# A change to a kernel

A Trainium2 kernel in raw Bass. Each change is traced through the code before it is run; then its result is given, and at the end why.

## The inputs

From the reference program:

~~~python
D_MODEL = 1024
BATCH = 1
SEQ = 512
DEPTH = 1
CHUNK = 64
N_META = 16
SB_HEADS = 4
SB_HEAD_DIM = 64
SB_WIDTH = SB_HEADS * SB_HEAD_DIM
SSM_WIDTH = D_MODEL // 2
SSM_GROUP = 16
SSM_GROUPS = SSM_WIDTH // SSM_GROUP
SSM_STATE = 64
FFN_DIM = ((8 * D_MODEL // 3 + 127) // 128) * 128
CONV_WIDTH = 3
Q_BLOCK = 128
N_BRANCH = 2
IN_WIDTH = 3 * SB_WIDTH + SSM_WIDTH + N_BRANCH * D_MODEL
RMS_EPS = 1e-6
DT_MIN = 1e-3
DT_MAX = 1e-1
A_RE_MAX = -1e-4
kernel_name = "hybrid_stickbreak_s5_convffn"
_drawn_inputs = setup_inputs
def setup_inputs(seed: int = 0) -> dict:
    key = jax.random.key(seed)
    ks = jax.random.split(key, 24)
    f32 = jnp.float32
    nrm = lambda k, shape, s: (jax.random.normal(k, shape, f32) * s).astype(f32)
    n_idx = jnp.arange(SSM_STATE, dtype=f32)
    log_step = jax.random.uniform(ks[8], (DEPTH, SSM_GROUPS), f32,
                                  math.log(DT_MIN), math.log(DT_MAX))
    return {
        "x": nrm(ks[0], (BATCH, SEQ, D_MODEL), 1.0),
        "meta_tokens": nrm(ks[1], (N_META, D_MODEL), 1.0),
        "norm1_g": 1.0 + nrm(ks[2], (DEPTH, D_MODEL), 0.01),
        "w_in": nrm(ks[3], (DEPTH, D_MODEL, IN_WIDTH), D_MODEL ** -0.5),
        "q_norm_g": 1.0 + nrm(ks[4], (DEPTH, SB_HEAD_DIM), 0.01),
        "k_norm_g": 1.0 + nrm(ks[5], (DEPTH, SB_HEAD_DIM), 0.01),
        "ssm_a_re": -0.5 * (1.0 + nrm(ks[6], (DEPTH, SSM_GROUPS, SSM_STATE), 0.01)),
        "ssm_a_im": math.pi * n_idx + nrm(ks[7], (DEPTH, SSM_GROUPS, SSM_STATE), 0.01),
        "ssm_log_step": log_step,
        "ssm_b_re": nrm(ks[9], (DEPTH, SSM_GROUPS, SSM_STATE, SSM_GROUP), (2 * SSM_GROUP) ** -0.5),
        "ssm_b_im": nrm(ks[10], (DEPTH, SSM_GROUPS, SSM_STATE, SSM_GROUP), (2 * SSM_GROUP) ** -0.5),
        "ssm_c_re": nrm(ks[11], (DEPTH, SSM_GROUPS, SSM_GROUP, SSM_STATE), (2 * SSM_STATE) ** -0.5),
        "ssm_c_im": nrm(ks[12], (DEPTH, SSM_GROUPS, SSM_GROUP, SSM_STATE), (2 * SSM_STATE) ** -0.5),
        "ssm_d": nrm(ks[13], (DEPTH, SSM_GROUPS, SSM_GROUP), 1.0),
        "w_glu": nrm(ks[14], (DEPTH, SSM_WIDTH, SSM_WIDTH), SSM_WIDTH ** -0.5),
        "b_glu": nrm(ks[15], (DEPTH, SSM_WIDTH), 0.01),
        "w_attn_proj": nrm(ks[16], (DEPTH, SB_WIDTH, D_MODEL), SB_WIDTH ** -0.5),
        "w_ssm_proj": nrm(ks[17], (DEPTH, SSM_WIDTH, D_MODEL), SSM_WIDTH ** -0.5),
        "w_o": nrm(ks[18], (DEPTH, D_MODEL, D_MODEL), D_MODEL ** -0.5),
        "norm2_g": 1.0 + nrm(ks[19], (DEPTH, D_MODEL), 0.01),
        "w_up": nrm(ks[20], (DEPTH, D_MODEL, 2 * FFN_DIM), D_MODEL ** -0.5),
        "conv_w": nrm(ks[21], (DEPTH, CONV_WIDTH, 2 * FFN_DIM), CONV_WIDTH ** -0.5),
        "conv_b": nrm(ks[22], (DEPTH, 2 * FFN_DIM), 0.01),
        "w_down": nrm(ks[23], (DEPTH, FFN_DIM, D_MODEL), FFN_DIM ** -0.5),
    }
def setup_inputs(seed=0):
    import zlib
    import numpy as np
    out = dict(_drawn_inputs(seed))
    spreads = {}
    factors = {'norm1_g': 8.0,
     'q_norm_g': 8.0,
     'k_norm_g': 8.0,
     'ssm_a_re': 64.0,
     'ssm_a_im': 40.408,
     'ssm_log_step': 40.328,
     'ssm_b_re': 57.776,
     'ssm_b_im': 57.92,
     'ssm_c_re': 57.32,
     'ssm_c_im': 57.576,
     'b_glu': 58.151,
     'norm2_g': 31.598,
     'conv_b': 32.596}
    for name, (base, spread) in spreads.items():
        noise = np.random.default_rng([zlib.crc32(name.encode()), seed]).standard_normal(out[name].shape)
        drawn = base * np.exp(spread * noise) if base else spread * noise
        out[name] = __import__('jax').numpy.asarray(drawn.astype(out[name].dtype))
    for name, factor in factors.items():
        out[name] = (out[name] * factor).astype(out[name].dtype)
    return out
~~~

## The kernel

This version passes the check below. Parts that the changes do not touch are left out, as marked.

~~~python
from contextlib import ExitStack
import concourse.bass as bass
from concourse import mybir
F32 = mybir.dt.float32
F32R = mybir.dt.float32r
BF16 = mybir.dt.bfloat16
ALU = mybir.AluOpType
ACT = mybir.ActivationFunctionType
P = 128
D = 1024
SEQ = 512
META = 16
L = META + SEQ
LATE0 = 12
LL = L - LATE0
HL, HLL = L // 2, LL // 2
KD = D // P
# ... lines 18 to 20 left out
GROUPS, GH, ST = 32, 16, 64
KS = SW // P
PAIRS = GROUPS // 2
FFN = 2816
KF = FFN // P
EPS = 1e-6
NXT = SEQ // P
COL_A = META + 2 * P
XPARTS = ((0, COL_A), (COL_A, L))
T8 = 8
NC = L // T8
RP = PAIRS // 4
ROUNDS = 4
# ... lines 34 to 44 left out
STK_DMAS = 4
# ... lines 46 to 48 left out
U_SSM, U_K, U_Q, U_V, U_GATE, U_GLU, U_LAST, U_PROJ, U_WO, U_UP, U_DOWN, U_END = \
    0, 4, 6, 8, 10, 25, 27, 28, 36, 44, 88, 104
U_PLAIN = 2
# ... lines 52 to 70 left out
STEPS = {0: [("angle", 0)], 1: [("angle", 1)], 2: [("columns", 0), ("angle", 2)],
# ... lines 72 to 76 left out
         12: [("prep", 2), ("turn_v", 1)] + [("scale", i) for i in range(4)], 13: [("readout", 1), ("state", 2)],
         14: [("prep", 3), ("turn_v", 2)], 15: [("readout", 2), ("state", 3), ("head", 0)],
         16: [("head", 1), ("readout", 3)],
         17: [("scores", 0)], 18: [("suffix", 0)], 19: [("values", 0), ("scores", 1)],
         20: [("suffix", 1)], 21: [("values", 1), ("scores", 2), ("gelu", 0)],
         22: [("suffix", 2)], 23: [("values", 2), ("scores", 3), ("gelu", 1)],
# ... lines 83 to 89 stand in the diff
         15: [("toep", 3)], 16: [("y_write", 2)], 18: [("y_write", 3)], 19: [("y_read", 0)]}
WO_FIRST = (6, 3)
# ... lines 92 to 95 left out
ROW_ARE, ROW_AIM, ROW_STEP, ROW_SKIP = 0, 32, 64, 96
# ... lines 97 to 100 left out
    return GATE_ORDER[unit - U_GATE if unit < U_GLU else unit - U_GATE - 2]
def is_gate(unit):
# ... lines 103 to 109 stand in the diff
    return max(region[3], other[3]), min(region[4], other[4])
def hybrid_trunk(nc, x, meta_tokens, norm1_g, w_in, q_norm_g, k_norm_g, ssm_a_re, ssm_a_im,
                 ssm_log_step, ssm_b_re, ssm_b_im, ssm_c_re, ssm_c_im, ssm_d, w_glu, b_glu,
                 w_attn_proj, w_ssm_proj, w_o, norm2_g, w_up, conv_w, conv_b, w_down, out):
# ... lines 114 to 120 stand in the diff
            return stack.enter_context(nc.sbuf_tensor(name, shape, dt))
        def sb(name, shape, dt=F32):
            return alloc(ctx, name, shape, dt)
        def sem(name):
            return ctx.enter_context(nc.semaphore(name))
        ps = ctx.enter_context(nc.psum_tensor("ps", [P, 8, 512], F32))
        raw = [sb(f"raw{i}", [P, UT * P]) for i in range(2)]
# ... lines 128 to 133 stand in the diff
        ones = sb("ones", [P, P])
        cols = sb("cols", [P, NCOLS])
        rb = sb("rb", [P, L])
        rt = sb("rt", [P, 4, NXT + 1])
        start = ExitStack()
        xtok = alloc(start, "xtok", [P, NXT + 2, D])
        stack = alloc(start, "stack", [P, 3, P])
        gain = alloc(start, "gain", [KD, P])
# ... lines 142 to 161 left out
        skip_i = alloc(skips, "skip_i", [GH, GROUPS, GH])
# ... lines 163 to 172 left out
        g1 = alloc(mix, "g1", [P, KD])
        early = ExitStack()
        turning = ExitStack()
        uy = alloc(turning, "uy", [P, 2, T8, NC])
# ... lines 177 to 190 left out
        toep = alloc(early, "toep", [P, 2 * RP, P])
        xst = alloc(early, "xst", [P, 2, RP, NC])
        colc = alloc(early, "colc", [P, P])
# ... lines 194 to 200 left out
        lst = alloc(early, "lst", [P, 2])
# ... lines 202 to 245 left out
        unit_done = sem("unit_done")
        drained = sem("drained")
        par_in = sem("par_in")
        stk_in = sem("stk_in")
        bc_in = sem("bc_in")
        x_in = [sem(f"x_in{i}") for i in range(NXT + 1)]
        ones_set = sem("ones_set")
        masks_set = sem("masks_set")
        stack_zero = sem("stack_zero")
        gain_in = sem("gain_in")
        stack_full = sem("stack_full")
        cols_t = sem("cols_t")
        g1_set = sem("g1_set")
        cols_set = sem("cols_set")
        colc_set = sem("colc_set")
        xt_ps = sem("xt_ps")
# ... lines 262 to 281 stand in the diff
        pw_set = sem("pw_set")
        ang_set = sem("ang_set")
# ... lines 284 to 294 left out
        u_out = [sem(f"u_out{i}") for i in range(ROUNDS)]
# ... lines 296 to 372 left out
        def psum2(bank, width, part=slice(0, P)):
            return ps[part, bank:bank + 2, 0:width]
# ... lines 375 to 397 left out
        def map_part(eng, link, r, c, t, n=RP):
            shape = [P, n, T8 + 1, GH]
            t = t[:, 0:n * (T8 + 1) * GH].rearrange("p (r n h) -> p r n h", r=n, h=GH)
            for r0 in range(0, RP, n):
                pr = slice(r * RP + r0, r * RP + r0 + n)
                a = [pw[:, i, :, pr].rearrange("p n r -> p r n").unsqueeze(3).broadcast_to(shape)
                     for i in range(2)]
                b = [ct[:, i, pr, :].unsqueeze(2).broadcast_to(shape) for i in range(2)]
                o = hout[r % HOUTS][:, c, r0:r0 + n]
                link(eng.tensor_tensor(o, a[0], b[c], ALU.mult))
                link(eng.tensor_tensor(t, a[1], b[1 - c], ALU.mult))
                link(eng.tensor_tensor(o, o, t, ALU.subtract if c else ALU.add))
# ... lines 410 to 416 stand in the diff
                count[0] += 1
                ins.then_inc(link, 1)
# ... lines 419 to 429 left out
        def move_taps(eng, r):
# ... lines 431 to 433 left out
            eng.wait_ge(masks_set, 3)
            for j in range(T8):
                p0 = GH * (T8 - 1 - j)
                eng.dma_start(toep[p0:p0 + GH, :, GH * j:P],
                              kern[:, :, 0:P - GH * j]).then_inc(kern_out[r], 16)
        block = ctx.enter_context(nc.Block())
        @block.sync
        def _(sp):
# ... lines 442 to 453 left out
            def source(unit):
# ... lines 455 to 464 left out
                if unit < U_PROJ:
                    c0 = 2 * P * (unit - U_GLU)
                    return halved(w_glu[0].rearrange("(k p) c -> p k c", p=P)[:, :, c0:c0 + 2 * P])
                if unit < U_WO:
                    c0 = P * (unit - U_PROJ)
                    return [w[0].rearrange("(k p) c -> p k c", p=P)[:, :, c0:c0 + P]
                            for w in (w_attn_proj, w_ssm_proj)]
                c0 = P * (unit - U_WO)
# ... lines 473 to 479 left out
            def x_load(i):
                sp.dma_start(xtok[:, i, :], x[0, i * P:(i + 1) * P, :]).then_inc(x_in[i], 16)
            sp.dma_start(xtok[0:META, NXT, :], meta_tokens).then_inc(x_in[NXT], 16)
# ... lines 483 to 501 left out
            for dst, src in rows:
                sp.dma_start(dst, src).then_inc(par_in, 16)
            def u_write(r):
                sp.wait_ge(drained, r + 1)
                sp.dma_start(u_dram[r * P:(r + 1) * P], uy[:, r % 2]).then_inc(u_out[r], 16)
            def u_read(two):
                rounds = slice(2 * two, 2 * two + 2)
                for u in u_out[rounds]:
                    sp.wait_ge(u, 16)
# ... lines 511 to 516 left out
            def toep_move(r):
                move_taps(sp, r)
            def y_write(r):
                sp.wait_ge(yg_set, r + 1)
                sp.dma_start(y_dram[r].rearrange("j h g c -> (j h) (g c)"),
                             yg[:].rearrange("p g c -> p (g c)")).then_inc(y_out[r], 16)
            def y_read(_):
                for r in range(ROUNDS):
                    sp.wait_ge(y_out[r], 16)
                sp.wait_ge(st_set, ROUNDS)
                sp.wait_ge(y_ps, ROUNDS)
                for g in range(2 * RP):
# ... lines 529 to 544 stand in the diff
                    is_k, t, _ = norm_of(i)
                    n, row = (0 if is_k else 4) + 2 * t, NORM_TILE * i
                    sp.dma_start(norm_dram[n:n + 2].rearrange("r b c -> r (b c)"),
                                 row_r[row:row + 2, :]).then_inc(norm_out, 16)
            def norm_read(_):
                sp.wait_ge(norm_out, 64)
                for i in range(4):
                    is_k, t, _ = norm_of(i)
                    w = HL if is_k else HLL
                    for h in range(2):
                        sp.dma_start(halves(sq[i][h * DH:h * DH + DH, 0:2 * w], w),
# ... lines 556 to 562 stand in the diff
                    sp.wait_ge(unit_done, done + 1)
                else:
                    sp.wait_ge(lo_ready, done + 1)
# ... lines 566 to 568 left out
            with sp.Fori(0, KF) as f:
                for part in range(2):
                    sp.wait_ge(lo_ready, f * 2 + (U_UP - 1 + part))
                    load(part, up_source(f, part))
            def store(m, s):
                sp.wait_ge(yt_set, m + 1)
                dst = out[0].rearrange("(t p) c -> p t c", p=P)[:, :, bass.ds(m * P, P)]
                sp.dma_start(dst, yt[s][:]).then_inc(out_done[s], 16)
            def down_load(m):
                for half in range(2):
                    sp.wait_ge(lo_ready, m * 2 + (U_DOWN - 1 + half))
# ... lines 580 to 587 left out
            for c in range(2):
                sp.wait_ge(yt_set, KD + c)
                dst = out[0].rearrange("(t p) c -> p t c", p=P)
                sp.dma_start(dst[:, 2 * c:2 * c + 2, (KD - 1) * P:KD * P], yt[1][:, 2 * c:2 * c + 2])\
                    .then_inc(out_done[1], 16)
            for s in range(2):
                sp.wait_ge(out_done[s], 16 * (KD // 2 + s))
        @block.gpsimd
        def _(pool):
            link = linker(pool, pool_link)
            pool.memset(ones[:], 1.0).then_inc(ones_set, 1)
            pool.memset(stack[:, 0, :], 0.0).then_inc(stack_zero, 1)
# ... lines 600 to 605 left out
            pool.nop().then_inc(masks_set, 1)
            pool.wait_ge(masks_set, 1)
# ... lines 608 to 614 left out
            pool.memset(pw[:, 1, 0, :], 0.0).then_inc(masks_set, 1)
            pool.wait_ge(masks_set, 2)
# ... lines 617 to 630 left out
            def plain_weights(unit):
                pool.wait_ge(raw_in[unit], 32)
                for k in range(KD):
                    o = raw[unit][:, k * P:(k + 1) * P]
                    pool.tensor_scalar(o, o, g1[:, k:k + 1], None, ALU.mult).then_inc(w_scaled, 1)
# ... lines 636 to 672 left out
            def input_map(r):
# ... lines 674 to 677 left out
                for r0 in range(0, RP, n):
                    pr = slice(r * RP + r0, r * RP + r0 + n)
                    cmul(pool, link, both(g_in[r % 2][:, :, r0:r0 + n]),
# ... lines 681 to 683 left out
                         tmp(n, T8, GH))
# ... lines 685 to 689 left out
                    map_part(pool, link, r, c, pt, RP if r < 2 else RP // 2)
                pool.nop().then_inc(h_pool, 1)
# ... lines 692 to 697 stand in the diff
            pool.wait_ge(masks_set, 3)
            small()
# ... lines 700 to 705 left out
            pool.tensor_copy(decay[:, :, 1:NC], sm[:, S_D2, :].unsqueeze(2)
                             .broadcast_to([P, PAIRS, NC - 1])).then_inc(decay_set, 1)
# ... lines 708 to 725 left out
            link(pool.affine_select(out=mask_last[:], in_=mask_last[:], compare_op=ALU.is_ge,
                                    fill=NEG, base=-first, pattern=[[0, META]],
                                    channel_multiplier=1))
            pool.affine_select(out=mask_last[:], in_=mask_last[:], compare_op=ALU.is_gt,
# ... lines 730 to 738 stand in the diff
                    .then_inc(m_sum, 1)
            for m in range(KD):
# ... lines 741 to 743 left out
                else:
                    pool.wait_ge(h_acc, m)
                    pool.tensor_tensor(acc[:], acc[:], sqh[m % 2][:], ALU.add).then_inc(h_acc, 1)
# ... lines 747 to 755 left out
        def _(act):
            link = linker(act, act_link)
            def split(unit, slot, n):
                act.wait_ge(raw_in[slot], (unit - slot) * 16 + 32)
                if not isinstance(unit, int) or unit >= 2:
                    act.wait_ge(unit_done, unit - 1)
# ... lines 762 to 764 left out
            act.dma_start(gain[:], norm1_g[0].rearrange("(m c) -> m c", c=P)).then_inc(gain_in, 16)
            act.dma_start(lst[ROW_STEP:ROW_STEP + PAIRS, :],
                          ssm_log_step[0].rearrange("(r g) -> r g", g=2)).then_inc(stk_in, 16)
            act.wait_ge(stack_zero, 1)
            act.dma_start(stack[ROW_ARE:ROW_ARE + PAIRS, 0, :],
                          ssm_a_re[0].rearrange("(r g) p -> r (g p)", g=2)).then_inc(stk_in, 16)
            act.dma_start(stack[ROW_AIM:ROW_AIM + PAIRS, 0, :],
                          ssm_a_im[0].rearrange("(r g) p -> r (g p)", g=2)).then_inc(stk_in, 16)
            act.dma_start(stack[ROW_SKIP:ROW_SKIP + GROUPS, 0, 0:GH], ssm_d[0])\
                .then_inc(stk_in, 16)
            def token_squares(i, seen):
                act.wait_ge(x_in[i], 16)
                if seen:
# ... lines 778 to 812 stand in the diff
            act.activation(sm[:, S_SINH, :], sm[:, S_TH, :], ACT.Sin, scale=0.5)\
# ... lines 814 to 823 stand in the diff
                w = L if is_k else LL
                act.wait_ge(drained, unit + 1)
                if not is_k:
                    act.activation(sq[i][:, LL:L], qT[:, t, 0:LATE0], ACT.Square)
                act.activation(sq[i][:, 0:w], (kT if is_k else qT)[:, t, 0:w], ACT.Square)\
                    .then_inc(sq_ready, 1)
            def norms(_):
# ... lines 831 to 835 left out
                act.activation(row_r, row_r, ACT.Exp, scale=-0.5).then_inc(rs_a, 1)
# ... lines 837 to 844 left out
            def prep(r):
# ... lines 846 to 850 left out
                if r:
                    act.wait_ge(kern_out[r - 1], 16 * T8)
# ... lines 853 to 860 left out
            def turn_v(i):
                act.wait_ge(v_t, i + 1)
                high, _, src = turned_v(i)
                act.activation(high, src, ACT.Copy).then_inc(vh_set, 1)
# ... lines 865 to 873 left out
            def head(h):
                own, other = halves_of(h)
                if h == 0:
                    act.wait_ge(masks_set, 4)
# ... lines 878 to 880 left out
                act.activation(k2[h % 2][own, :], kT[own, h // 2], ACT.Copy).then_inc(kh_set, 1)
# ... lines 882 to 884 left out
            def scores(h):
# ... lines 886 to 888 left out
                for two in (BANKS[0:2], BANKS[2:4]):
# ... lines 890 to 901 left out
                    for b in two:
                        o = bank_cols(b)
                        act.activation(aw[:, o], aw[:, o], ACT.Ln, bias=1.0).then_inc(z_ln, 1)
# ... lines 905 to 940 left out
            def gelu(i):
                if i == 0:
                    act.wait_ge(y_in, 32 * RP)
                for r in (2 * i, 2 * i + 1):
                    act.activation(gh[:, r].rearrange("p (c j) -> p c j", j=T8),
                                   yT[:, r].rearrange("p j c -> p c j"), ACT.Copy)\
                        .then_inc(gh_set, 1)
            steps = {"square": squares, "norms": norms, "prep": prep, "readout": readout, "turns": turns,
# ... lines 949 to 959 stand in the diff
                                             .rearrange("p (c j) -> p c j", j=T8), ACT.Copy)
                    ins.then_inc(drained, 1)
                elif unit < U_HEADS:
                    if is_gate(unit) and gate_of(unit) == 12:
                        act.wait_ge(normed, 4)
                    act.activation(*unit_tile(unit), ACT.Copy)\
                        .then_inc(gate_raw if is_gate(unit) else drained, 1)
                if is_glu(unit):
                    act.wait_ge(unit_done, unit + 1)
# ... lines 969 to 975 left out
            def glu_hi(unit):
                act.wait_ge(av_ps, HEADS)
                for mm in range(2):
                    m = 2 * (unit - U_GLU) + mm
                    act.wait_ge(glu_val, m + 1)
                    act.activation(sh[:, m], gt[mm][:], ACT.Copy).then_inc(sh_set, 1)
# ... lines 982 to 1004 left out
            def mixed_hi(m):
                act.wait_ge(m_sum, m + 1)
                act.activation(mh[:, m, 0:LL], ma[m % 2][:], ACT.Copy).then_inc(mh_set, 1)
# ... lines 1008 to 1017 left out
            for m in range(KD):
# ... lines 1019 to 1022 left out
                act.activation(xh[:, m, 0:LL], hT[:, m, LATE0:L], ACT.Copy,
                               scale=cols[:, COL_N2 + m:COL_N2 + m + 1]).then_inc(zh_set, 1)
# ... lines 1025 to 1038 left out
            def up(f, s, tiles=KD):
                for part in range(2):
# ... lines 1041 to 1046 left out
                    act.activation(cv[s][:, part], ut[s][:, part, 2:2 + SEQ], ACT.Identity,
                                   bias=cols[:, bass.ds(m + COL_CB, 1)],
                                   scale=cols[:, bass.ds(m + COL_CW, 1)]).then_inc(cv_a, 1)
# ... lines 1050 to 1062 left out
            def turned(m, s, stored):
# ... lines 1064 to 1066 left out
                act.activation(yt[s][:], ps[:, 4 + s, :].rearrange("p (t c) -> p t c", c=P),
                               ACT.Copy).then_inc(yt_set, 1)
# ... lines 1069 to 1081 left out
            for c in range(2):
                act.wait_ge(yt_ps, KD + c)
                act.activation(yt[1][:, 2 * c:2 * c + 2],
                               ps[:, 5 + c, 0:2 * P].rearrange("p (t c) -> p t c", c=P),
                               ACT.Copy).then_inc(yt_set, 1)
        @block.vector
        def _(dve):
# ... lines 1089 to 1094 left out
            def newton(r, v, t, factor=1.0):
                link(dve.scalar_tensor_tensor(t, v, -0.5 * factor, r, ALU.mult, ALU.mult))
                link(dve.tensor_tensor(t, t, r, ALU.mult))
                return dve.scalar_tensor_tensor(r, t, 1.5 * factor, r, ALU.add, ALU.mult)
            def token_squares(i, seen):
                n, col = (P, i + 1) if i < NXT else (META, 0)
                dve.wait_ge(x_in[i], 16)
                if seen:
                    dve.wait_ge(ss_d, seen)
                dve.scalar_tensor_tensor(uy[0:n].rearrange("p k j c -> p (k j c)")[:, 0:D],
                                         xtok[0:n, i, :], 1.0, xtok[0:n, i, :], ALU.mult, ALU.mult,
# ... lines 1106 to 1134 stand in the diff
                link(dve.tensor_tensor(s(o), s(a), s(b), op))
            are = colc[:, ROW_ARE:ROW_ARE + PAIRS]
            aim = colc[:, ROW_AIM:ROW_AIM + PAIRS]
            def angles():
# ... lines 1139 to 1144 left out
                for c in (CW1, CW2, CW3):
                    link(dve.scalar_tensor_tensor(s(S_TH), s(S_N), -c, s(S_TH), ALU.mult, ALU.add))
                dve.tensor_scalar(s(S_TH), s(S_TH), PI_BELOW, -PI_BELOW, ALU.min, ALU.max)\
                   .then_inc(small_v, 1)
            def denominator():
                tt(S_T1, S_LRE, S_LRE, ALU.mult)
# ... lines 1151 to 1188 stand in the diff
                    dve.wait_ge(y_ps, r - HOUTS + 1)
                if r == 0:
                    dve.wait_ge(pw_set, 1)
                    for u in u_out:
                        dve.wait_ge(u, 16)
# ... lines 1194 to 1199 stand in the diff
            def angle(part):
                ang, n = rot[:, 1], rot[:, 0]
                if part == 0:
                    link(dve.tensor_scalar(s(S_PHI), s(S_TH), float(T8), None, ALU.mult))
# ... lines 1204 to 1207 left out
                    dve.wait_ge(masks_set, 3)
# ... lines 1209 to 1222 left out
            def columns(i):
                dve.wait_ge(cols_t, 2 + i)
# ... lines 1225 to 1235 left out
            def norms(_):
                dve.wait_ge(rs_a, 1)
                newton(row_r, row_v, row_t).then_inc(rows_set, 1)
            def scale(i):
                is_k, tile, _ = norm_of(i)
                w = HL if is_k else HLL
                dst = (kT if is_k else qT)[:, tile, 0:2 * w]
# ... lines 1243 to 1381 left out
            def evacuate(unit):
                dve.wait_ge(unit_done, unit + 1)
                dve.tensor_copy(*unit_tile(unit)).then_inc(gate_late, 1)
            steps = {"columns": columns, "out_map": out_map, "angle": angle, "turns": turns,
                     "norms": norms, "scale": scale, "prep": prep, "state": state,
# ... lines 1387 to 1390 left out
                return 6 if U_PROJ <= unit < U_WO else KD
            for unit in range(U_PROJ):
# ... lines 1393 to 1398 stand in the diff
                if is_glu(unit):
                    glu(unit)
# ... lines 1401 to 1406 left out
            for m in range(KD):
# ... lines 1408 to 1412 left out
                dve.wait_ge(unit_done, unit + 1)
# ... lines 1414 to 1422 left out
            def z_lo(m):
                dve.wait_ge(zh_set, m + 1)
                dve.scalar_tensor_tensor(xl[:, m, 0:LL], hT[:, m, LATE0:L],
# ... lines 1426 to 1432 stand in the diff
                dve.tensor_tensor(hT[:, m, LATE0:L], joined(4 + 2 * (m % 2), CUT_LATE),
                                  hT[:, m, LATE0:L], ALU.add).then_inc(h_set, 1)
# ... lines 1435 to 1445 left out
            newton(rb[:, 0:LL], nv[:], sqh[0][:]).then_inc(r2_set, 1)
# ... lines 1447 to 1453 left out
            def up(f, s_, tiles=KD):
                for part in range(2):
                    dve.wait_ge(unit_done, f * 2 + (U_UP + 1 + part))
                    if part == 0 and not (isinstance(f, int) and f < 2):
                        dve.wait_ge(cv_v, f * 2 - 2)
                    dve.tensor_tensor(ut[s_][:, part], joined(4 * s_ + 2 * part, CUT_LATE),
                                      rb[:, 0:LL], ALU.mult).then_inc(up_v, 1)
# ... lines 1461 to 1482 left out
            def down(m, s_):
# ... lines 1484 to 1486 left out
                dve.wait_ge(unit_done, m * 2 + (U_DOWN + 2))
                if not (isinstance(m, int) and m < 2):
                    dve.wait_ge(yt_ps, m - 1)
                dve.tensor_tensor(yo[s_][:], ps[:, s_, :],
                                  hT[:, bass.ds(m, 1), META:L].rearrange("p a c -> p (a c)"),
                                  ALU.add).then_inc(y_add, 1)
# ... lines 1493 to 1499 left out
            for c in range(2):
                t = slice(2 * P * c, 2 * P * (c + 1))
                dve.wait_ge(unit_done, U_END - 1 + c)
                dve.tensor_tensor(yo[1][:, t], ps[:, 1 + c, 0:2 * P],
                                  hT[:, KD - 1, META + 2 * P * c:META + 2 * P * (c + 1)],
                                  ALU.add).then_inc(y_add, 1)
        @block.tensor
        def _(pe):
# ... lines 1508 to 1522 left out
            whole = (slice(0, HL), slice(HL, L))
            tokens = (slice(LATE0, HL), slice(HL, L))
            late = (slice(0, HL), slice(HL, LL))
            def whole_outs(bank):
                return [ps[:, bank, 0:HL], ps[:, bank + 1, 0:HL]]
            def idle_products(n):
# ... lines 1529 to 1556 stand in the diff
                        pe.wait_ge(w_scaled, KD * unit + k + 1)
                    ins = pe.matmul(ps[:, 2 * unit + c, 0:HL], raw[unit][:, k * P:(k + 1) * P],
                                    hT[:, k, c * HL:(c + 1) * HL], start=k == 0, stop=k == KD - 1)
                if c:
# ... lines 1561 to 1571 stand in the diff
            for c in range(2):
                plain_half(1, c)
            def columns(i):
                if i:
                    pe.wait_ge(par_in, 16 * PAR_DMAS)
                    pe.transpose(ps[:, 6, 0:P], stack[:, 1, :], ident[:])
                    n2 = NCOLS - P
                    pe.transpose(ps[:, 6, P:P + n2], stack[0:n2, 2, :], ident[0:n2, 0:n2])\
                      .then_inc(cols_t, 1)
# ... lines 1581 to 1586 left out
                ins.then_inc(cols_t, 1)
            def norms(_):
                pe.wait_ge(sq_ready, 4)
                for c in range(2):
                    for i in range(4):
                        c0 = c * (HL if norm_of(i)[0] else HLL)
# ... lines 1593 to 1616 left out
            def state(r):
                pe.wait_ge(win_set, r + 1)
                pe.wait_ge(u_in[r // 2], 16 * T8)
# ... lines 1620 to 1928 left out
def kernel(**inputs):
# ... lines 1930 to 1935 left out
    for name in _INS:
        a = _np.ascontiguousarray(inputs[name])
        arrays[f"in_{name}_dram"] = a
        args.append(nc.dram_tensor(f"in_{name}_dram", a.shape, _mybir.dt.from_np(a.dtype),
                                   kind="ExternalInput").ap())
# ... lines 1941 to 1943 left out
~~~

## The check

Each version is built for the chip and then run in the instruction-level simulator with its race detector on. The run must end, and the outputs must be finite and agree with the reference within bounds. A version can fail by a data race, a semaphore race, a deadlock, NaN or inf, wrong values, a read of memory that it has not written, or a refusal by the build. The simulator fills memory that was never written with NaN and refuses most reads of bytes that still belong to an earlier tile.

## Change 1, to the kernel above

~~~diff
--- before.py
+++ after.py
@@ -83,7 +83,7 @@
          24: [("suffix", 3)], 25: [("values", 3)]}
 MOVES = {2: [("u_write", 0)], 3: [("u_write", 1)], 4: [("u_write", 2)],
          5: [("u_read", 0), ("u_write", 3)], 6: [("u_read", 1)],
-         7: [("rms_write", 0)], 8: [("rms_read", 0)], 9: [("toep", 0)],
+         9: [("toep", 0)],
          11: [("norm_write", 0)],
          12: [("norm_read", 0), ("toep", 1), ("y_write", 0)],
          14: [("toep", 2), ("y_write", 1)],
@@ -103,7 +103,9 @@
     return U_GATE <= unit < U_GLU or unit == U_LAST
 def is_glu(unit):
     return U_GLU <= unit < U_LAST
-R_COLS = (slice(0, 3), slice(3, NXT + 1))
+XS_HERE = 5
+R_SPANS = ((NXT, 0, 0, META, 0), (0, 0, 0, P, META), (1, 0, 0, HL - META - P, META + P),
+           (1, 1, HL - META - P, P, 0), (2, 1, 0, P, 2 * P + META - HL), (3, 1, 0, P, 3 * P + META - HL))
 def bank_cols(b):
     return slice(BANK_OFF[b], BANK_OFF[b] + BANK_COLS[b])
 def shared_queries(region, other):
@@ -114,7 +116,6 @@
     u_dram = nc.dram_tensor("u_dram", (SW, T8, NC), F32, kind="Internal").ap()
     y_dram = nc.dram_tensor("y_dram", (ROUNDS, T8, GH, 2 * RP, NC), F32, kind="Internal").ap()
     norm_dram = nc.dram_tensor("norm_dram", (8, 2, HL), F32, kind="Internal").ap()
-    rms_dram = nc.dram_tensor("rms_dram", (L,), F32, kind="Internal").ap()
     ctx = ExitStack()
     with ctx:
         def alloc(stack, name, shape, dt=F32):
@@ -128,6 +129,9 @@
         hi = [sb(f"hi{i}", [P, UT * P], F32R) for i in range(2)]
         lo = [sb(f"lo{i}", [P, UT * P], F32R) for i in range(2)]
         xh = sb("xh", [P, KD, L], F32R)
+        scaled = ExitStack()
+        xs = alloc(scaled, "xs", [P, KD, L])
+        scaled.close()
         xl = sb("xl", [P, KD, L], F32R)
         hT = sb("hT", [P, KD, L])
         ident = sb("ident", [P, P])
@@ -262,20 +266,19 @@
         xt_a = sem("xt_a")
         xt_d = sem("xt_d")
         w_scaled = sem("w_scaled")
-        x_scaled_a = sem("x_scaled_a")
-        x_scaled_d = sem("x_scaled_d")
+        gain_t = sem("gain_t")
+        rb_ps = sem("rb_ps")
+        rb_set = sem("rb_set")
+        xs_d = sem("xs_d")
+        xs_p = sem("xs_p")
         rt_r = sem("rt_r")
         den_set = sem("den_set")
-        h_raw = sem("h_raw")
         xh_set = sem("xh_set")
         x_ready = sem("x_ready")
         ss_a = sem("ss_a")
         ss_d = sem("ss_d")
         rt_v = sem("rt_v")
         rt_a = sem("rt_a")
-        rms_set = sem("rms_set")
-        rms_out = sem("rms_out")
-        rb_in = sem("rb_in")
         small_a = sem("small_a")
         small_v = sem("small_v")
         ct_set = sem("ct_set")
@@ -410,7 +413,7 @@
         def halves(ap, width):
             return ap.rearrange("p (b c) -> p b c", c=width)
         def x_bank(part, k):
-            return k if part == 0 else 4 + k % 4
+            return ps[:, k, 0:COL_A] if part == 0 else ps[:, 2 + k // 2, 2 * P * (k % 2):][:, 0:L - COL_A]
         def linker(eng, link):
             count = [0]
             def wait_for(ins):
@@ -529,16 +532,6 @@
                     sp.dma_start(yT[GH * g:GH * (g + 1)].rearrange("p r j c -> p (r j) c"),
                                  y_dram[:, :, :, g].rearrange("r j h c -> h (r j) c"))\
                         .then_inc(y_in, 16)
-            def rms_write(_):
-                sp.wait_ge(rms_set, 1)
-                sp.dma_start(rms_dram[0:META].unsqueeze(1), rt[0:META, 3, 0:1],
-                             allow_slow_non_contiguous=True).then_inc(rms_out, 16)
-                sp.dma_start(rms_dram[META:L].rearrange("(i p) -> p i", p=P), rt[:, 3, 1:NXT + 1],
-                             allow_slow_non_contiguous=True)\
-                    .then_inc(rms_out, 16)
-            def rms_read(_):
-                sp.wait_ge(rms_out, 32)
-                sp.dma_start(rb[:], rms_dram.partition_broadcast(P)).then_inc(rb_in, 16)
             def norm_write(_):
                 sp.wait_ge(rows_set, 1)
                 for i in range(4):
@@ -556,7 +549,7 @@
                                      norm_dram[(0 if is_k else 4) + 2 * t + h, :, 0:w]
                                      .partition_broadcast(DH)).then_inc(norm_in[i], 16)
             move = {"norm_write": norm_write, "norm_read": norm_read,
-                    "rms_write": rms_write, "rms_read": rms_read, "u_write": u_write, "u_read": u_read, "toep": toep_move, "y_write": y_write,
+                    "u_write": u_write, "u_read": u_read, "toep": toep_move, "y_write": y_write,
                     "y_read": y_read}
             for done in range(U_UP - 2):
                 if done < U_PLAIN:
@@ -692,6 +685,11 @@
             pool.wait_ge(g1_set, 1)
             plain_weights(0)
             plain_weights(1)
+            pool.wait_ge(xt_a, KD)
+            pool.wait_ge(xt_d, KD)
+            pool.wait_ge(rb_set, 1)
+            for k in range(XS_HERE, KD):
+                pool.tensor_tensor(xs[:, k], hT[:, k], rb[:], ALU.mult).then_inc(xs_p, 1)
             link(pool.memset(toep[:], 0.0))
             link(pool.memset(decay[:], 0.0))
             pool.memset(xst[:], 0.0).then_inc(masks_set, 1)
@@ -730,9 +728,6 @@
                                fill=NEG, base=first, pattern=[[1, META]],
                                channel_multiplier=-1).then_inc(masks_set, 1)
             pool.wait_ge(masks_set, 4)
-            pool.wait_ge(rb_in, 16)
-            for k in range(KD):
-                pool.tensor_tensor(hT[:, k, :], hT[:, k, :], rb[:], ALU.mult).then_inc(h_raw, 1)
             for m in range(KD):
                 pool.wait_ge(m_gated, m + 1)
                 pool.tensor_tensor(ma[m % 2][:], ma[m % 2][:], mb[m % 2][:], ALU.add)\
@@ -778,35 +773,27 @@
                     act.wait_ge(ss_a, seen)
                 act.activation(xtok[:, NXT + 1, :], xtok[:, i, :], ACT.Square,
                                accum_out=rt[:, 0, i + 1:i + 2]).then_inc(ss_a, 1)
-            def token_root(part):
-                c = R_COLS[part]
-                act.wait_ge(rt_v, part + 1)
-                link(act.activation(rt[:, 2, c], rt[:, 1, c], ACT.Ln))
-                act.activation(rt[:, 2, c], rt[:, 2, c], ACT.Exp, scale=-0.5).then_inc(rt_a, 1)
-            def token_scale(part, i):
-                act.wait_ge(rt_r, part + 1)
-                if part:
-                    act.wait_ge(ss_d, 3)
-                act.activation(xtok[:, i, :], xtok[:, i, :], ACT.Copy, scale=rt[:, 2, i + 1:i + 2])\
-                    .then_inc(x_scaled_a, 1)
+            def token_root():
+                act.wait_ge(rt_v, 1)
+                link(act.activation(rt[:, 2], rt[:, 1], ACT.Ln))
+                act.activation(rt[:, 2], rt[:, 2], ACT.Exp, scale=-0.5).then_inc(rt_a, 1)
             def turned_x(part):
                 c0, c1 = XPARTS[part]
                 for k in range(0, KD, 2):
                     act.wait_ge(xt_ps, part * KD + k + 1)
-                    act.activation(hT[:, k, c0:c1], ps[:, x_bank(part, k), 0:c1 - c0], ACT.Copy)\
+                    act.activation(hT[:, k, c0:c1], x_bank(part, k), ACT.Copy)\
                         .then_inc(xt_a, 1)
             act.wait_ge(masks_set, 1)
             token_squares(0, 0)
-            token_root(0)
-            token_scale(0, 1)
+            turned_x(0)
+            token_squares(2, 1)
+            token_root()
             act.wait_ge(colc_set, 1)
             act.activation(sm[:, S_STEP, :], colc[:, ROW_STEP:ROW_STEP + PAIRS], ACT.Exp)\
                 .then_inc(small_a, 1)
-            token_squares(2, 1)
-            turned_x(0)
-            token_root(1)
-            token_scale(1, 3)
             turned_x(1)
+            act.wait_ge(rb_ps, 1)
+            act.activation(halves(rb[:], HL), psum2(6, HL), ACT.Copy).then_inc(rb_set, 1)
             act.wait_ge(small_v, 2)
             act.activation(sm[:, S_MAG, :], sm[:, S_LST, :], ACT.Exp)
             act.activation(sm[:, S_SIN, :], sm[:, S_TH, :], ACT.Sin)
@@ -814,10 +801,12 @@
                 .then_inc(small_a, 1)
             act.preload_act_table_set("natural_log_exp_and_others")
             act.nop().then_inc(hi_ready, U_PLAIN)
-            act.wait_ge(xt_a, KD)
-            act.wait_ge(xt_d, KD)
             for k in range(KD):
-                act.activation(xh[:, k], hT[:, k], ACT.Copy, scale=g1[:, k:k + 1])\
+                if k < XS_HERE:
+                    act.wait_ge(xs_d, k + 1)
+                else:
+                    act.wait_ge(xs_p, k - XS_HERE + 1)
+                act.activation(xh[:, k], xs[:, k], ACT.Copy, scale=g1[:, k:k + 1])\
                     .then_inc(xh_set, 1)
             def squares(i):
                 is_k, t, unit = norm_of(i)
@@ -949,11 +938,13 @@
                      "head": head, "scores": scores,
                      "suffix": suffix, "values": values, "gelu": gelu, "turn_v": turn_v}
             def evacuate(unit):
+                if unit < U_PLAIN:
+                    return
                 if unit < U_HEADS:
                     act.wait_ge(unit_done, unit + 1)
                 if unit < U_K:
-                    if unit >= 2:
-                        act.wait_ge(u_out[unit - 2], 16)
+                    act.wait_ge(drained, unit)
+                    act.wait_ge(u_out[unit - 2], 16)
                     dst = uy[:, unit % 2].rearrange("p j (k c) -> p k c j", k=2)
                     for k in range(2):
                         ins = act.activation(dst[:, k], ps[:, 2 * (unit % 2) + k, 0:HL]
@@ -1106,29 +1097,25 @@
                                          accum_out=rt[0:n, 0, col:col + 1]).then_inc(ss_d, 1)
             dve.wait_ge(masks_set, 1)
             token_squares(NXT, 0)
+            dve.wait_ge(gain_t, 1)
+            dve.tensor_copy(g1[:], ps[:, 1, COL_A:COL_A + KD]).then_inc(g1_set, 1)
             token_squares(1, 1)
-            def token_mean(part):
-                c = R_COLS[part]
-                dve.wait_ge(ss_d, 2 + part)
-                dve.wait_ge(ss_a, 1 + part)
-                dve.tensor_scalar(rt[:, 1, c], rt[:, 0, c], 1.0 / D, EPS, ALU.mult, ALU.add)\
+            def token_mean():
+                dve.wait_ge(ss_d, 3)
+                dve.wait_ge(ss_a, 2)
+                dve.tensor_scalar(rt[:, 1], rt[:, 0], 1.0 / D, EPS, ALU.mult, ALU.add)\
                    .then_inc(rt_v, 1)
-            def token_rate(part):
-                c = R_COLS[part]
-                dve.wait_ge(rt_v, part + 1)
-                dve.wait_ge(rt_a, part + 1)
-                newton(rt[:, 2, c], rt[:, 1, c], rt[:, 0, c]).then_inc(rt_r, 1)
-                dve.wait_ge(rt_r, part + 1)
-            def token_scale(i):
-                n, col = (P, i + 1) if i < NXT else (META, 0)
-                dve.tensor_scalar(xtok[0:n, i, :], xtok[0:n, i, :], rt[0:n, 2, col:col + 1], None,
-                                  ALU.mult).then_inc(x_scaled_d, 1)
+            def token_rate():
+                dve.wait_ge(rt_v, 1)
+                dve.wait_ge(rt_a, 1)
+                newton(rt[:, 2], rt[:, 1], rt[:, 0]).then_inc(rt_r, 1)
             def turned_x(part):
                 c0, c1 = XPARTS[part]
                 for k in range(1, KD, 2):
                     dve.wait_ge(xt_ps, part * KD + k + 1)
-                    dve.tensor_copy(hT[:, k, c0:c1], ps[:, x_bank(part, k), 0:c1 - c0])\
-                       .then_inc(xt_d, 1)
+                    dve.tensor_copy(hT[:, k, c0:c1], x_bank(part, k)).then_inc(xt_d, 1)
+                    if part == 0 and k == 1:
+                        step_rows()
             def s(i):
                 return sm[:, i, :]
             def tt(o, a, b, op):
@@ -1151,38 +1138,45 @@
                 link(dve.tensor_tensor(s(S_T2), aim, aim, ALU.mult))
                 tt(S_DEN, S_T1, S_T2, ALU.add)
                 dve.reciprocal(s(S_DEN), s(S_DEN)).then_inc(den_set, 1)
-            token_mean(0)
-            dve.wait_ge(stk_in, 16 * STK_DMAS)
-            sr = slice(ROW_STEP, ROW_STEP + PAIRS)
-            dve.tensor_copy(stack[sr, 0, :].rearrange("r (g p) -> r g p", g=2),
-                            lst[sr].unsqueeze(2).broadcast_to([PAIRS, 2, ST]))\
-               .then_inc(stack_full, 1)
-            token_rate(0)
-            token_scale(0)
-            token_scale(NXT)
+            def step_rows():
+                dve.wait_ge(stk_in, 16 * STK_DMAS)
+                sr = slice(ROW_STEP, ROW_STEP + PAIRS)
+                dve.tensor_copy(stack[sr, 0, :].rearrange("r (g p) -> r g p", g=2),
+                                lst[sr].unsqueeze(2).broadcast_to([PAIRS, 2, ST]))\
+                   .then_inc(stack_full, 1)
+            turned_x(0)
+            token_squares(3, 2)
+            token_mean()
             dve.wait_ge(cols_t, 1)
-            dve.tensor_copy(g1[:], ps[:, 0, P:P + KD]).then_inc(g1_set, 1)
-            dve.tensor_copy(colc[:], ps[:, 0, 0:P]).then_inc(colc_set, 1)
+            dve.tensor_copy(colc[:], ps[:, 0, COL_A:COL_A + P]).then_inc(colc_set, 1)
             dve.wait_ge(colc_set, 1)
             dve.tensor_scalar(s(S_LRE), are, A_RE_MAX, None, ALU.min).then_inc(small_v, 1)
-            token_squares(3, 2)
-            turned_x(0)
-            token_mean(1)
+            token_rate()
             dve.wait_ge(small_v, 1)
             denominator()
-            token_rate(1)
-            token_scale(2)
             angles()
             turned_x(1)
             dve.nop().then_inc(lo_ready, U_PLAIN)
-            dve.tensor_tensor(rt[:, 3], rt[:, 1], rt[:, 2], ALU.mult).then_inc(rms_set, 1)
-            dve.tensor_tensor(skip_i[:], ident[0:GH, 0:GH].unsqueeze(1)
-                              .broadcast_to([GH, GROUPS, GH]),
-                              colc[0:GH, ROW_SKIP:ROW_SKIP + GROUPS].unsqueeze(2)
-                              .broadcast_to([GH, GROUPS, GH]), ALU.mult)
+            def u_evacuate(unit):
+                dve.wait_ge(unit_done, unit + 1)
+                dve.wait_ge(rb_set, 1)
+                dst = uy[:, unit % 2].rearrange("p j (k c) -> p k c j", k=2)
+                for k in range(2):
+                    ins = dve.tensor_tensor(dst[:, k], ps[:, 2 * unit + k, 0:HL]
+                                            .rearrange("p (c j) -> p c j", j=T8),
+                                            rb[:, k * HL:(k + 1) * HL]
+                                            .rearrange("p (c j) -> p c j", j=T8), ALU.mult)
+                ins.then_inc(drained, 1)
+            dve.wait_ge(rb_ps, 1)
+            dve.wait_ge(xt_a, KD)
+            dve.wait_ge(xt_d, KD)
+            for k in range(XS_HERE):
+                dve.tensor_tensor(halves(xs[:, k], HL), halves(hT[:, k], HL),
+                                  psum2(6, HL), ALU.mult).then_inc(xs_d, 1)
+            u_evacuate(0)
             for k in range(KD):
                 dve.wait_ge(xh_set, k + 1)
-                dve.scalar_tensor_tensor(xl[:, k], hT[:, k], g1[:, k:k + 1], xh[:, k].bitcast(F32),
+                dve.scalar_tensor_tensor(xl[:, k], xs[:, k], g1[:, k:k + 1], xh[:, k].bitcast(F32),
                                          ALU.mult, ALU.subtract).then_inc(x_ready, 1)
             def out_map(r):
                 if r >= HOUTS:
@@ -1194,6 +1188,11 @@
                 map_part(dve, link, r, 0, mod_flat)
                 dve.nop().then_inc(h_dve, 1)
             mod_flat = mod[:].rearrange("p i r c -> p (i r c)")
+            def skips_set():
+                dve.tensor_tensor(skip_i[:], ident[0:GH, 0:GH].unsqueeze(1)
+                                  .broadcast_to([GH, GROUPS, GH]),
+                                  colc[0:GH, ROW_SKIP:ROW_SKIP + GROUPS].unsqueeze(2)
+                                  .broadcast_to([GH, GROUPS, GH]), ALU.mult)
             def rounded(o, n):
                 link(dve.tensor_scalar(n, o, 1.0 / TWO_PI, ROUND_MAGIC, ALU.mult, ALU.add))
                 link(dve.tensor_scalar(n, n, ROUND_MAGIC, None, ALU.subtract))
@@ -1393,6 +1392,9 @@
                 if unit >= U_HEADS and is_gate(unit):
                     evacuate(unit)
                 split(unit + 2, unit % 2, tiles_of(unit + 2))
+                if unit == 0:
+                    u_evacuate(1)
+                    skips_set()
                 for name, i in STEPS.get(unit, []):
                     if name in steps:
                         steps[name](i)
@@ -1426,7 +1428,6 @@
                                          cols[:, COL_N2 + m:COL_N2 + m + 1],
                                          xh[:, m, 0:LL].bitcast(F32), ALU.mult, ALU.subtract)\
                    .then_inc(z_ready, 1)
-            dve.wait_ge(h_raw, KD)
             for m in range(KD):
                 unit = U_WO + m
                 dve.wait_ge(unit_done, unit + 1)
@@ -1529,28 +1530,33 @@
                 for _ in range(n):
                     pe.matmul(ps[:, 7, 0:P], ones[:], ones[:], start=True, stop=True)
             pe.wait_ge(ones_set, 1)
-            idle_products(20)
-            pe.wait_ge(masks_set, 2)
-            pe.wait_ge(stack_full, 1)
-            pe.wait_ge(stk_in, 16 * STK_DMAS)
+            idle_products(12)
+            pe.wait_ge(masks_set, 1)
             pe.wait_ge(gain_in, 16)
-            pe.transpose(ps[:, 0, 0:P], stack[:, 0, :], ident[:])
-            pe.transpose(ps[:, 0, P:P + KD], gain[:], ident[0:KD, 0:KD]).then_inc(cols_t, 1)
+            pe.transpose(ps[:, 1, COL_A:COL_A + KD], gain[:], ident[0:KD, 0:KD]).then_inc(gain_t, 1)
             idle_products(8)
             def turn_x(part, k):
                 mine = ((NXT, 0), (0, META), (1, META + P)) if part == 0 else ((2, 0), (3, P))
-                if k == 0:
-                    pe.wait_ge(x_scaled_d, 2 + part)
-                    pe.wait_ge(x_scaled_a, 1 + part)
-                if part == 0 and k == 0:
-                    pe.wait_ge(colc_set, 1)
-                if part == 1:
-                    pe.wait_ge(xt_d if k % 2 else xt_a, k // 2 + 3)
                 for i, c0 in mine:
                     n = P if i < NXT else META
-                    ins = pe.transpose(ps[:, x_bank(part, k), c0:c0 + n],
+                    if k == 0:
+                        pe.wait_ge(x_in[i], 16)
+                    ins = pe.transpose(x_bank(part, k)[:, c0:c0 + n],
                                        xtok[0:n, i, k * P:(k + 1) * P], ident[0:n, 0:n])
                 ins.then_inc(xt_ps, 1)
+            def turn_stack():
+                pe.wait_ge(masks_set, 2)
+                pe.wait_ge(stack_full, 1)
+                pe.wait_ge(stk_in, 16 * STK_DMAS)
+                pe.transpose(ps[:, 0, COL_A:COL_A + P], stack[:, 0, :], ident[:]).then_inc(cols_t, 1)
+            def spread_rates():
+                pe.wait_ge(rt_r, 1)
+                for i, half, t0, t1, c0 in R_SPANS:
+                    n, col = (P, i + 1) if i < NXT else (META, 0)
+                    ins = pe.matmul(ps[:, 6 + half, c0:c0 + t1 - t0],
+                                    rt[0:n, 2, col:col + 1].broadcast_to([n, P]), ident[0:n, t0:t1],
+                                    start=True, stop=True)
+                ins.then_inc(rb_ps, 1)
             def plain_half(unit, c):
                 for k in range(KD):
                     if c == 0:
@@ -1561,11 +1567,14 @@
                     ins.then_inc(unit_done, 1)
             for k in range(KD):
                 turn_x(0, k)
+                if k == KD // 2:
+                    turn_stack()
             pe.wait_ge(xt_a, KD // 2)
             pe.wait_ge(xt_d, KD // 2)
             plain_half(0, 0)
             for k in range(KD):
                 turn_x(1, k)
+            spread_rates()
             pe.wait_ge(xt_a, KD)
             pe.wait_ge(xt_d, KD)
             plain_half(0, 1)
~~~

### Trace

1. Hunks in order.
- MOVES drops `rms_write` and `rms_read`.
- `R_COLS` gives way to `XS_HERE = 5` and `R_SPANS`; `rms_dram` goes.
- `xs` is allocated and closed just before `xl`.
- Semaphores: `gain_t`, `rb_ps`, `rb_set`, `xs_d`, `xs_p` replace `x_scaled_*`, `h_raw`, `rms_*`, `rb_in`.
- `x_bank` now returns an AP: bank k for part 0, half of bank 2+k//2 for part 1.
- Pool forms `xs[5..7]`, and its late rescale of `hT` goes.
- ACT: a single `token_root`, no token scaling, `rb` copied from banks 6 and 7, `xh` made from `xs`, units 0 and 1 not evacuated.
- DVE: `g1` from bank 1, `colc` from bank 0 at column 272, `xs[0..4]`, `u_evacuate`, later `skips_set`; the wait on `h_raw` goes.
- PE: `gain` turned early, raw `xtok` turned, `turn_stack`, `spread_rates`.

2. Arithmetic. The old path turned scaled tokens. The new one turns raw tokens, multiplies by weights carrying `g1`, then `u_evacuate` multiplies by `rb`. The rate is per token, which is a column of the product, so the value is the same. For other units, `xs = hT*rb` and `xh` takes `scale=g1`. `hT` stays raw, so the removed rescale and its `h_raw` wait are no longer needed before `joined(...) + hT`.

3. Does `R_SPANS` cover 528 columns? HL is 264. Bank 6 receives 0:16, 16:144 and 144:264 (tile 1, tokens 0:120). Bank 7 receives 0:8 (tokens 120:128), 8:136 and 136:264. The matmul has rates as lhsT broadcast over 128 columns and identity as rhs, giving each token's rate on all partitions. Each region is written once with `start=True`; clearing bits leaves earlier data. Coverage is exact.

4. Does `xs` over `xl` corrupt anything? Both are [128, 8, 528] of four-byte elements, and `scaled.close()` precedes the allocation of `xl`, so they can share bytes. `xl[:, k]` is written after `dve.wait_ge(xh_set, k + 1)`, which follows ACT's read of `xs[:, k]`. The DVE operation reads and writes index k element by element at the same place. For k=0 and 4, DVE wrote `xs`; for k=5 and 7, Pool did, and `xs_p` to ACT to `xh_set` carries that order. Nothing is lost.

5. Is there a deadlock? DVE needs `gain_t`, given by PE after `masks_set` 1 and `gain_in`. PE reaches `turn_stack` after `turn_x(0, 4)`; `stack_full` comes from `step_rows`, run after k=1, needing only `xt_ps` 2. Pool's `plain_weights` need `g1_set`, given early. `plain_half(0, 0)` then runs, followed by `turn_x(1, ·)`. `spread_rates` needs `rt_r`, which needs `rt_a`, which ACT gives after `turned_x(0)`. `rb_ps` reaches ACT and DVE, and Pool's wait on `rb_set` follows. `masks_set` 3 comes after that, and the printed DVE wait for it is inside `angle`, in the unit loop. No cycle appears in the printed lines.

6. `drained` now has two writers. DVE adds 1 for unit 0 and 1 for unit 1. ACT at unit 2 does `act.wait_ge(drained, unit)`, so it starts at 2; at unit 3 it waits for 3, its own. Each threshold is met by one fixed set of increments. `uy` as square scratch is finished too: `token_mean` waits `ss_d` 3 before any `u_evacuate`.

7. The gain transpose uses `ident` after `masks_set` 1, where 2 was awaited before. The Pool lines that make `ident` are left out, so which count covers it cannot be told here. That remains an open risk.

8. Part 0 banks. `turn_x(0, k)` writes columns 0:272 of bank k. The gain result sits at bank 1, columns 272:280, and DVE reads it after `gain_t`. PE then issues eight idle products on bank 7 and `turn_x(0, 0)` and `turn_x(0, 1)`; the latter writes bank 1. Which wait holds it behind the DVE read? It waits only on `x_in` at k=0. `g1_set` is awaited by Pool, not by PE at this point. The bytes differ, but bank and quadrants are the same. The Trainium skill's PSUM page says a TensorE write and a VectorE read in one bank and quadrant collide whether or not the columns are disjoint.

9. Part 1 banks. L - COL_A is 256. k=0 takes bank 2 columns 0:256, k=1 takes bank 2 columns 256:512, k=2 and 3 bank 3, k=6 and 7 bank 5. PE's old wait on `xt_d if k % 2 else xt_a` is removed. Reuse after part 0 is covered by `xt_a` 4 and `xt_d` 4, so bytes are safe.

Inside part 1, `turn_x(1, 0)` raises `xt_ps` to 9 and ACT may read bank 2. PE goes on to `turn_x(1, 1)`, writing bank 2, with no wait. When `xt_ps` is 10, DVE reads the other half of bank 2, with nothing ordering it against ACT's read. The same holds for each pair through k=6 and 7. In the version before, part 1 used bank 4 + k%4 with a wait before each reuse, so neighbours k and k+1 were in different banks.

10. Further pairs of the same sort. `turn_stack` writes bank 0 at 272:400 while ACT may be reading k=0 from bank 0. DVE reads `colc` from bank 0 after `token_mean`, while `plain_half(0, 0)` writes bank 0 columns 0:264, waiting on `xt_a`, `xt_d` and `w_scaled` but not on `colc_set`. After `rb_ps`, ACT copies banks 6 and 7 to `rb` while DVE reads them for `xs[0..4]`; neither waits for the other. The PSUM page counts reads against reads from two engines.

11. Byte-level PSUM order is otherwise sound: `plain_half(1, ·)` writes banks 2 and 3 after `xt_a` 8 and `xt_d` 8. `u_evacuate` waits `unit_done`, with one PSUM operand and `rb` from SBUF, which is legal.

12. Weighing. Values, counts and waits close, and no byte overlap is left unordered in the printed lines. What does not close is bank sharing: the gain read against `turn_x(0, 1)` is met first, and the packed halves of banks 2 to 5, read by ACT while PE writes or DVE reads the neighbour, are the broadest. No semaphore orders these on any schedule. The forecast is a PSUM bank conflict, reported as a data race; the lesser doubts are the unseen `ident` lines and whether disjoint columns of one bank are held to conflict.

Verdict before the run: it fails with a data race (chance of passing: 40 in 100).

### Result

The version failed with a data race.

~~~text
PsumBankConflict: PSUM bank conflict (core 0): PE WRITE(ps) and the earlier DVE READ(ps) both use PSUM bank 1, partitions 0-31, and nothing orders them: the earlier instruction is DVE instruction #2 and engine PE is only synchronized with DVE instructions through #0.
Prior Instruction I-1732 : DVE TensorCopy wait:S[gain_t]>=1 out=[dt.float32@g1_set:[[8, 128], [1, 8]]] in=[dt.float32@ps_set+784:[[4096, 128], [1, 8]]]  update:S[g1_set]++1
Current Instruction I-2744 :  PE Matmult out=[dt.float32@ps_set+512:[[4096, 128], [1, 16]]] in=[dt.float32@ident_set:[[128, 16], [1, 16]], dt.float32@xtok_set+4224:[[6144, 16], [1, 128]]] start_tensor_calc=True stop_tensor_calc=True is_transpose=True tile_size=(32, 128) tile_position=(0, 0) 
~~~

## Trying a fix

Step 8 found it: I-1732 is DVE's `g1` copy (`gain_t`, offset 784 = bank 1, column 272), and I-2744 is PE's `turn_x(0, 1)` at 512. PE must await `g1_set`. Steps 9 and 10 name the like slips in banks 0 and 2 to 7, mended too.

~~~diff
--- before.py
+++ after.py
@@ -414,5 +414,6 @@
             return ap.rearrange("p (b c) -> p b c", c=width)
         def x_bank(part, k):
-            return ps[:, k, 0:COL_A] if part == 0 else ps[:, 2 + k // 2, 2 * P * (k % 2):][:, 0:L - COL_A]
+            return ps[:, k, 0:COL_A] if part == 0 else \
+                ps[:, 2 + k % 2 + 2 * (k // 4), 2 * P * (k // 2 % 2):][:, 0:L - COL_A]
         def linker(eng, link):
             count = [0]
@@ -1168,5 +1169,5 @@
                                             .rearrange("p (c j) -> p c j", j=T8), ALU.mult)
                 ins.then_inc(drained, 1)
-            dve.wait_ge(rb_ps, 1)
+            dve.wait_ge(rb_set, 1)
             dve.wait_ge(xt_a, KD)
             dve.wait_ge(xt_d, KD)
@@ -1536,6 +1537,9 @@
             pe.transpose(ps[:, 1, COL_A:COL_A + KD], gain[:], ident[0:KD, 0:KD]).then_inc(gain_t, 1)
             idle_products(8)
+            pe.wait_ge(g1_set, 1)
             def turn_x(part, k):
                 mine = ((NXT, 0), (0, META), (1, META + P)) if part == 0 else ((2, 0), (3, P))
+                if part == 1 and k % 4 > 1:
+                    pe.wait_ge(xt_d if k % 2 else xt_a, KD // 2 + k // 2)
                 for i, c0 in mine:
                     n = P if i < NXT else META
@@ -1548,4 +1552,5 @@
                 pe.wait_ge(masks_set, 2)
                 pe.wait_ge(stack_full, 1)
+                pe.wait_ge(xt_a, 1)
                 pe.wait_ge(stk_in, 16 * STK_DMAS)
                 pe.transpose(ps[:, 0, COL_A:COL_A + P], stack[:, 0, :], ident[:]).then_inc(cols_t, 1)
@@ -1572,4 +1577,5 @@
             pe.wait_ge(xt_a, KD // 2)
             pe.wait_ge(xt_d, KD // 2)
+            pe.wait_ge(colc_set, 1)
             plain_half(0, 0)
             for k in range(KD):
~~~

Each shared bank now has one reader at a time: k and k+2 share a bank and an engine, and PE awaits counts 5 or 7 before the second half. `colc_set`, `xt_a` and `rb_set` order banks 0, 6 and 7. No new wait depends on later PE work, so no cycle appears. The risk lies in left-out lines: an early PE use of bank 6 or 7, or a reader of the later `skip_i`. A pass is likelier than not. Chance of passing: 72 in 100.

The patched version passed the check.

The pass confirms the reported pair cured, with no second fault in the simulator; the patched version was not run on a chip. The hunks for banks 0 and 2 to 7 were not tested alone. `pe.wait_ge(g1_set, 1)` also holds `turn_x(0, 0)`, which writes bank 0; just before `turn_x(0, 1)` would do. Given up: the pairing of k with k+1, and DVE's reads of banks 6 and 7 beside ACT's copy.

## Why change 1 failed

The rule that decides it, from the Trainium skill's PSUM page, goes by bank and 32-partition quadrant, whatever the columns. Before the change the gain lay in bank 0 beside `colc`, and `pe.wait_ge(colc_set, 1)` at part 0, k 0 held PE behind both DVE copies.

A chip is exposed too: per that page, an overlap raises `PSUM_COLLISION`, with wrong data likely. Whether the two overlap there is a matter of timing.

The trace in hindsight. The forecast was right. Step 8 decided it: it named the pair and the missing wait.

Step 5 is false in "needing only `xt_ps` 2": `step_rows` also waits `stk_in` for 16 * 4 = 64. No cycle follows from that.

Steps 9 and 10 named further conflicts, which no run reported, since the failing run stopped at the first. By the bank rule they stand, and the patched version orders each or puts its two sides in different banks.

Step 7 rested on left-out `ident` lines; the pass, which leaves that wait alone, settles it for the simulator. The step 12 doubt about disjoint columns is settled by the message.

To carry over. When a change moves a small PSUM result into another bank or drops a PE wait, list each ScalarE and VectorE access to that bank in the quadrants PE writes, whatever the columns, and find the wait that orders it against PE's writes and against the other engine's accesses there.
